# A change to a kernel

A Trainium2 kernel in raw Bass. Each change is traced through the code before it is run; then its result is given, and at the end why.

## The inputs

From the reference program:

~~~python
D_MODEL = 1024
BATCH = 1
SEQ = 2048
DEPTH = 1
CHUNK = 64
N_META = 16
Q_BLOCK = 128
MIX_WIDTH = D_MODEL
EPS = 1e-6
NEG = -1e30
DA_HEADS = 4
DA_WIDTH = MIX_WIDTH // 2
DA_V_DIM = DA_WIDTH // DA_HEADS
DA_HEAD_DIM = DA_V_DIM // 2
DA_QK = DA_HEADS * 2 * DA_HEAD_DIM
MLA_HEADS = 4
MLA_WIDTH = MIX_WIDTH - DA_WIDTH
MLA_V = MLA_WIDTH // MLA_HEADS
MLA_NOPE = 128
MLA_ROPE = 64
MLA_Q_RANK = D_MODEL // 4
MLA_KV_RANK = D_MODEL // 8
ROPE_THETA = 10000.0
IN_SIZES = (DA_QK, DA_QK, DA_WIDTH, MLA_Q_RANK, MLA_KV_RANK, MLA_ROPE)
IN_WIDTH = sum(IN_SIZES)
IN_SPLITS = tuple(int(s) for s in np.cumsum(IN_SIZES)[:-1])
D_FF = 4 * D_MODEL
kernel_name = "hymba_diffattn_mla_sandwich_block"
_drawn_inputs = setup_inputs
def setup_inputs(seed: int = 0) -> dict:
    key = jax.random.key(seed)
    ks = jax.random.split(key, 24)
    f32 = jnp.float32
    def nrm(k, shape, scale):
        return jax.random.normal(k, shape, f32) * scale
    def gain(k, shape):
        return 1.0 + 0.02 * jax.random.normal(k, shape, f32)
    return {
        "x": nrm(ks[0], (BATCH, SEQ, D_MODEL), 1.0),
        "meta_tokens": nrm(ks[1], (N_META, D_MODEL), 1.0),
        "g_attn_pre": gain(ks[2], (DEPTH, D_MODEL)),
        "w_in": nrm(ks[3], (DEPTH, D_MODEL, IN_WIDTH), D_MODEL ** -0.5),
        "da_lambda_q1": nrm(ks[4], (DEPTH, DA_HEAD_DIM), 0.1),
        "da_lambda_k1": nrm(ks[5], (DEPTH, DA_HEAD_DIM), 0.1),
        "da_lambda_q2": nrm(ks[6], (DEPTH, DA_HEAD_DIM), 0.1),
        "da_lambda_k2": nrm(ks[7], (DEPTH, DA_HEAD_DIM), 0.1),
        "g_da_sub": gain(ks[8], (DEPTH, DA_V_DIM)),
        "g_mla_q": gain(ks[9], (DEPTH, MLA_Q_RANK)),
        "w_mla_q_up": nrm(ks[10], (DEPTH, MLA_Q_RANK, MLA_HEADS * (MLA_NOPE + MLA_ROPE)), MLA_Q_RANK ** -0.5),
        "g_mla_kv": gain(ks[11], (DEPTH, MLA_KV_RANK)),
        "w_mla_kv_up": nrm(ks[12], (DEPTH, MLA_KV_RANK, MLA_HEADS * (MLA_NOPE + MLA_V)), MLA_KV_RANK ** -0.5),
        "w_o": nrm(ks[13], (DEPTH, MIX_WIDTH, D_MODEL), MIX_WIDTH ** -0.5),
        "g_attn_post": gain(ks[14], (DEPTH, D_MODEL)),
        "g_mlp_pre": gain(ks[15], (DEPTH, D_MODEL)),
        "w_ff1": nrm(ks[16], (DEPTH, D_MODEL, D_FF), D_MODEL ** -0.5),
        "w_ff2": nrm(ks[17], (DEPTH, D_FF, D_MODEL), D_FF ** -0.5),
        "g_mlp_post": gain(ks[18], (DEPTH, D_MODEL)),
    }
def setup_inputs(seed=0):
    import zlib
    import numpy as np
    out = dict(_drawn_inputs(seed))
    spreads = {}
    factors = {'g_da_sub': 26.389,
     'g_mla_q': 8.0,
     'g_mla_kv': 8.0,
     'g_attn_post': 10.396,
     'g_mlp_pre': 38.593,
     'g_mlp_post': 62.882,
     'da_lambda_k1': 4.626,
     'da_lambda_q2': 4.882}
    for name, (base, spread) in spreads.items():
        noise = np.random.default_rng([zlib.crc32(name.encode()), seed]).standard_normal(out[name].shape)
        drawn = base * np.exp(spread * noise) if base else spread * noise
        out[name] = __import__('jax').numpy.asarray(drawn.astype(out[name].dtype))
    for name, factor in factors.items():
        out[name] = (out[name] * factor).astype(out[name].dtype)
    return out
~~~

## The kernel

This version passes the check below. Parts that the changes do not touch are left out, as marked.

~~~python
import math
from contextlib import ExitStack
import numpy as np
import concourse.bass as bass
from concourse import mybir
F32 = mybir.dt.float32
F32R = mybir.dt.float32r
ALU = mybir.AluOpType
ACT = mybir.ActivationFunctionType
AX = mybir.AxisListType
P = 128
D = 1024
# ... lines 13 to 16 left out
NT = SEQ // P
KD = D // P
# ... lines 19 to 21 left out
DA_H, DA_HD, DA_V = 4, 64, 128
# ... lines 23 to 32 left out
LP = 2176
# ... lines 34 to 45 left out
def aligned(nc, ctx, name, shape, dt=F32, side="left"):
    n = math.prod(shape[1:])
    tile = ctx.enter_context(nc.sbuf_tensor(name, [shape[0], n + -n % (P if n >= P else 32)], dt, side=side))[:, 0:n]
    names = ["a", "b", "c", "d"][:len(shape) - 1]
    return tile if len(names) == 1 else tile.rearrange(f"p ({' '.join(names)}) -> p {' '.join(names)}", **dict(zip(names, shape[1:])))
class Memory:
    def __init__(self, nc, ctx, used):
        self.nc, self.ctx, self.used, self.sems = nc, ctx, used, []
# ... lines 54 to 56 left out
    def sb(self, name, shape, dt=F32):
        return aligned(self.nc, self.ctx, name, shape, dt)
    def ps(self, name, cols=512):
        return self.ctx.enter_context(self.nc.psum_tensor(name, [P, cols], F32))
    def sem(self, name):
        self.sems.append(self.nc.alloc_semaphore(name))
        return self.sems[-1]
class Programs:
    def sync(self, program):
        self.sp = program
# ... lines 67 to 87 left out
        for sem in self.stored:
            engine.wait_ge(sem, 32 * 2 * DA_W // P)
def in_proj(nc, io, scr, u_hi, u_lo, ident, g_col, eps, cv_w, up, shared):
# ... lines 91 to 95 left out
    with ExitStack() as ctx:
        mem = Memory(nc, ctx, io.used)
# ... lines 98 to 114 left out
        sums_ready, hi_ready, lo_ready = (mem.sem(f"qk_{s}_ready") for s in ("sums", "hi", "lo"))
# ... lines 116 to 125 left out
        stage = Programs()
        @stage.sync
        def _(sp):
            def load(n):
                if n >= NX:
                    sp.wait_ge(xn_ready, n - NX + 1)
                r0, rows = TILES[n]
                sp.dma_start(xt[0:rows, n % NX, :], io.meta if n == 0 else io.x[0, r0 - META:r0 - META + rows, :]).then_inc(x_loaded[n % NX], 16)
# ... lines 134 to 192 left out
        def _(act):
# ... lines 194 to 205 left out
            def split(m, u):
                act.wait_ge(w_gained, m + 1)
                if not (isinstance(m, int) and m < FIRST):
                    act.wait_ge(sums_ready, NQ * FIRST - 1 if isinstance(m, int) and m == FIRST else NQ * (m - 1))
                act.activation(weights(w_hi, u), w_raw[:, u], ACT.Copy).then_inc(w_hi_ready, 1)
# ... lines 211 to 250 left out
        def _(dve):
# ... lines 252 to 265 left out
            def split(m, u):
                dve.wait_ge(w_hi_ready, m + 1)
                dve.tensor_tensor(weights(w_lo, u), w_raw[:, u], f32(weights(w_hi, u)), ALU.subtract).then_inc(w_lo_ready, 1)
# ... lines 269 to 303 left out
        def _(pe):
# ... lines 305 to 313 left out
            def sums(bank, u, c0, n):
# ... lines 315 to 319 left out
            def product(m, u):
                pe.wait_ge(w_lo_ready, m + 1)
                for q, (c0, n) in enumerate(EVEN_CHUNKS):
                    if isinstance(m, int) and m == FIRST:
                        pe.wait_ge(lo_ready, NQ * FIRST - (1 if q == 0 else 0))
                    else:
                        pe.wait_ge(lo_ready, NQ * (m - 1) + q + 1)
                    sums(ps[q], u, c0, n)
# ... lines 328 to 351 left out
def cv_proj(nc, io, scr, u_hi, u_lo, ident, g_col, eps, cv_w, up, shared, ahead):
    W = CV_W
    NP = 4
    with ExitStack() as ctx:
        mem = Memory(nc, ctx, io.used)
# ... lines 357 to 373 left out
        sums_ready, ssq_ready, root_ready, rstd_ready = (mem.sem(f"cv_{s}_ready") for s in ("sums", "ssq", "root", "rstd"))
# ... lines 375 to 381 left out
        stage = Programs()
# ... lines 383 to 430 left out
        def _(act):
            def split(g):
                if g >= NP:
                    act.wait_ge(w_gained, 1)
                    if g < 2 * NP - 1:
                        act.wait_ge(w_read, g - NP + 1)
                    else:
                        act.wait_ge(sums_ready, N)
                q = g % NP
                act.activation(quarter_of(w_hi, q), cv_w[:, q * KP:(q + 1) * KP], ACT.Copy).then_inc(w_hi_ready, 1)
# ... lines 441 to 481 left out
        def _(dve):
            def split(g):
                q = g % NP
                dve.wait_ge(w_hi_ready, g + 1)
                dve.tensor_tensor(quarter_of(w_lo, q), cv_w[:, q * KP:(q + 1) * KP], f32(quarter_of(w_hi, q)),
                                  ALU.subtract).then_inc(w_lo_ready, 1)
# ... lines 488 to 527 left out
        def _(pe):
            def product(m):
                c0, rows = TILES[m % N]
                if m >= N + 2:
                    pe.wait_ge(v_copied, m - 1 - N)
                elif m >= 2:
                    pe.wait_ge(cn_ready, m - 1)
                for k in range(KD):
                    if m % N == 0 and k % KP == 0:
                        pe.wait_ge(w_lo_ready, NP * (m // N) + k // KP + 1)
                    for i, (a, w) in enumerate(((u_hi, w_hi), (u_hi, w_lo), (u_lo, w_hi))):
                        t = pe.matmul(ps[m % 2][0:rows, :], a[:, k, c0:c0 + rows], quarter_of(w, k // KP)[:, k % KP],
                                      start=(k == 0 and i == 0), stop=(k == KD - 1 and i == 2))
                    if m == N - 1 and k % KP == KP - 1 and k < KD - 1:
                        t.then_inc(w_read, 1)
                t.then_inc(sums_ready, 1)
# ... lines 544 to 580 left out
    sb = lambda name, shape: aligned(nc, ctx, f"up_{name}", shape, side="right")
# ... lines 582 to 607 left out
def mla_up(nc, io, scr, ident, up, ahead, shared):
    KQ = QR // P
    NPC = SEQ // 512
    with ExitStack() as ctx:
        mem = Memory(nc, ctx, io.used)
# ... lines 613 to 625 left out
        NB = 8
# ... lines 627 to 630 left out
        sums_ready, rot_ready, fold_hi_ready = (mem.sem(f"mu_{s}_ready") for s in ("sums", "rot", "fold_hi"))
# ... lines 632 to 647 left out
        bank, first_banks = NB // 2, []
# ... lines 649 to 675 left out
        stage = Programs()
# ... lines 677 to 817 left out
    sb = lambda name, shape, dt: aligned(nc, ctx, f"ahead_{name}", shape, dt)
# ... lines 819 to 867 left out
def attention(nc, io, scr, ident, ahead, latent):
# ... lines 869 to 872 left out
    with ExitStack() as ctx:
        mem = Memory(nc, ctx, io.used)
# ... lines 875 to 882 left out
        NTB = 3
# ... lines 884 to 893 left out
        ps_t = [mem.ps(f"da_ps_t{i}") for i in range(NTB)]
# ... lines 895 to 950 left out
        def head_steps():
            steps = []
            for p, rows_part in enumerate(row_steps(row_steps([])[1])[0]):
# ... lines 954 to 957 left out
                done = 0
# ... lines 959 to 983 left out
            return [("product" if t < tiles_of(g) else "out", b, g) + ((t,) if t < tiles_of(g) else ())
                    for b, g in groups for t in range(tiles_of(g) + 1)]
# ... lines 986 to 1010 left out
        stage = Programs()
# ... lines 1012 to 1114 left out
        def _(dve):
            def chunk(h, n, pair, u):
# ... lines 1117 to 1128 left out
                nth = sum(1 for m in range(n) if chunks[m][:2] == (i, c))
# ... lines 1130 to 1182 left out
        def _(pe):
# ... lines 1184 to 1210 left out
            def product(h, g, t, **at):
                n, rows_of = kt_base[g] + t, key_cols(t)[1]
                pe.wait_ge(copied, NKT * h + n + 1)
                if t == 0:
                    pe.wait_ge(v_loaded[0], 32 * (h + 1))
                    if not (isinstance(h, int) and h == 0 and g == 0):
                        pe.wait_ge(o_copied, NG * h + g)
                elif t % 4 == 1 and t > 1:
                    pe.wait_ge(v_loaded[t // 4], 16 * (h + 1))
                c0 = P * first_tile(g, t)
                pe.matmul(ps_o[:, c0:512], v_meta[:, :] if t == 0 else v[:, t - 1], pT[0:rows_of, n % NPT, c0:512],
                          start=t == 0, stop=t == tiles_of(g) - 1).then_inc(pv_done, 1)
# ... lines 1223 to 1226 left out
class MixStart:
    W_AHEAD = 4
    def __init__(self, nc, mem, ctx, wide, latent):
# ... lines 1230 to 1244 left out
        with ExitStack() as place:
            place.enter_context(nc.psum_tensor("mix_ps_filler", [P, D], F32))
# ... lines 1247 to 1256 left out
def latent_attention(nc, io, scr, ident, work, ahead, mix):
# ... lines 1258 to 1260 left out
    with ExitStack() as ctx:
        mem = Memory(nc, ctx, io.used)
# ... lines 1263 to 1270 left out
        NTB = 3
# ... lines 1272 to 1283 left out
        ps_t = [mem.ps(f"ml_ps_t{i}") for i in range(NTB)]
# ... lines 1285 to 1333 left out
        def head_steps():
            steps = []
            for p, rows_part in enumerate(row_steps(row_steps([])[1])[0]):
# ... lines 1337 to 1340 left out
                done = 0
# ... lines 1342 to 1362 left out
            return [("product" if t < tiles_of(g) else "out", b, g) + ((t,) if t < tiles_of(g) else ())
                    for b, g in groups for t in range(tiles_of(g) + 1)]
# ... lines 1365 to 1388 left out
        stage = Programs()
# ... lines 1390 to 1512 left out
        def _(dve):
            def chunk(h, n, pair, u):
# ... lines 1515 to 1523 left out
                nth = n - first_chunk(i)
# ... lines 1525 to 1578 left out
        def _(pe):
# ... lines 1580 to 1607 left out
            def product(h, g, t, **at):
# ... lines 1609 to 1636 left out
KH = KD // 2
KINDS = ("p1", "p5", "p6", "p3", "p7", "p2", "p4")
# ... lines 1639 to 1650 left out
def moving_source(io, scr, g, kind):
    if kind in SUMS:
        return scr.t[g, SUMS[kind]]
    return quarter(io, scr, g, *{"p1": (0, 0), "p2": (1, 0), "p3": (1, 1)}[kind])
class Ring:
# ... lines 1656 to 1676 left out
        return self.tile[self.slot("moving", g, kind)][:, :, :]
    def load(self, sp, source, *name):
        slot = self.slot(*name)
        sp.dma_start(self.tile[slot][:, :, :], source).then_inc(self.loaded[slot], 16)
# ... lines 1681 to 1691 left out
def load_last_quarter(sp, io, scr, ring, g):
    done = ring.sums_before(g)
# ... lines 1694 to 1697 left out
def make_sum(dve, ring, g, i):
    done = ring.sums_before(g)
# ... lines 1700 to 1713 left out
def stationary_tiles(nc, mem):
    raw = Arrays()
    raw.tile = mem.sb("st_raw", [P, 2, 2, KD, P])
    raw.loaded = [mem.sem(f"st_raw_loaded{u}") for u in range(2)]
    return raw
def load_stationary(sp, io, scr, raw, n):
    u, g = n % 2, group_of(n)
    at = n - first_of(g)
    for r in range(2):
# ... lines 1723 to 1728 left out
        sp.dma_start(raw.tile[:, u, r], src).then_inc(raw.loaded[u], 16)
class First:
    def __init__(self, nc, mem, mix):
        self.mv_hi, self.mv_lo, self.st_hi, self.st_lo = {}, {}, {}, {}
        for k in KINDS[:2]:
            self.mv_hi[k], self.mv_lo[k] = (mem.sb(f"ff_mv_{s}_{k}", [P, KH, 512], F32R) for s in ("hi", "lo"))
# ... lines 1735 to 1740 stand in the diff
        self.ps_r = mem.ps("ff_ps_r")
        mem.ps("ff_ps_m0_place", D)
        self.ps_m = [mix.ps_m0, mem.ps("ff_ps_m1", D)]
# ... lines 1744 to 1749 stand in the diff
    def sums(self):
        return {"p5": self.ps_r[:, :], "p6": self.ps_m[0][:, 512:D], "p7": self.ps_m[1][:, 0:512], "p3": self.ps_m[1][:, 512:D]}
    def wait_stored(self, engine, *which):
        for sems in which:
            for sem in sems:
                engine.wait_ge(sem, 16 * NT // 2)
def mix_out(nc, io, scr, work, ident, ring, raw, early, mix):
    with ExitStack() as ctx:
        mem = Memory(nc, ctx, io.used)
        xres, hn = work[:, 0:2], work[:, 2:4]
        w_hi, w_lo = (had + [rest[:, k] for k in range(KD - len(had))] for had, rest in
                      ((had, mem.sb(f"mo_w_{s}", [P, KD - len(had), D], F32R)) for s, had in (("hi", mix.w_hi), ("lo", mix.w_lo))))
        ones = mix.v_raw[:, 2 * KD]
        g_post = mix.o_out[:, :, :].rearrange("p a n -> p (a n)")
        y = mix.y
        y_hi, y_lo = [mix.y_hi, mix.y_hi_second], [mix.y_lo, mem.sb("mo_y_lo", [P, KD, P], F32R)[:, :, :]]
        sq = y_rstd = early.pieces[:, 3 * D:3 * D + DA_H * P]
        h = early.pieces[:, 0:2 * D].rearrange("p (u n) -> p u n", u=2)
        eps = mem.sb("mo_eps", [P, 1])
        g_pre = mem.sb("mo_g_pre", [P, KD])
        u_out = early.pieces[:, 2 * D:3 * D].rearrange("p (k t) -> p k t", k=KD)
        stat = mem.sb("mo_stat", [P, 2, 6])
        ps_r, ps_m = early.ps_r, early.ps_m
        ps_t = mem.ps("mo_ps_t", D)
        const_loaded, const_set = mem.sem("mo_const_loaded"), mem.sem("mo_const_set")
# ... lines 1775 to 1779 left out
        post_ready, h_ready, hn_ready, hT_ready = (mem.sem(f"mo_{s}_ready") for s in ("post", "h", "hn", "hT"))
        u_ready = mem.sem("mo_u_ready")
        h_stored, u_stored = early.h_stored, early.u_stored
        sums = {k: bank.rearrange("p (k c) -> p k c", k=KH) for k, bank in early.sums().items()}
# ... lines 1784 to 1790 left out
                body(s, s % 2, s // 2, s < NT, True, False)
        FIRST_SUM = 9
# ... lines 1793 to 1799 stand in the diff
                sp.dma_start(xres[:, u], flat(io.x[:, ds(t * P, P), :])).then_inc(x_loaded[u], 16)
            def store_u(t, u):
                hold(sp, u_ready, t + 1)
                sp.dma_start(scr.u[:, :, ds(t * P, P)], u_out).then_inc(u_stored[u], 16)
            sp.dma_start(g_pre[:, :], io.g_mlp_pre).then_inc(const_loaded, 16)
            for sem in mix.o_stored:
                sp.wait_ge(sem, 16 * 2 * MLA_H)
            sp.dma_start(g_post, io.g_attn_post.broadcast_to([P, D])).then_inc(const_loaded, 16)
# ... lines 1808 to 1812 left out
            def body(s, u, nth, prep, post, first):
# ... lines 1814 to 1820 left out
                if isinstance(s, int) and s == FIRST_SUM + 5:
                    sp.wait_ge(ring.t_made, 3)
                    sp.wait_ge(ring.t_stored, 16)
                    sp.wait_ge(early.mv_lo_ready, 2)
# ... lines 1825 to 1835 left out
                if isinstance(s, int) and s in QUARTER_AT:
                    for v in range(2):
                        sp.wait_ge(u_stored[v], 16 * len(range(v, QUARTER_TILES[s], 2)))
                    i = QUARTER_AT.index(s)
                    ring.load(sp, quarter(io, scr, 0, *((0, 0), (0, 1), (1, 1))[i]), "sum", 0, i)
                if isinstance(s, int) and s == NT:
                    store_sum(sp, scr, ring, 0, "p4")
# ... lines 1843 to 1848 stand in the diff
            pool.memset(ones[:, :], 1.0 / DA_V).then_inc(const_set, 1)
            pool.memset(eps[:, :], EPS).then_inc(const_set, 1)
            def body(s, u, nth, prep, post, first):
                if not post:
                    return
                if not first:
                    pool.wait_ge(hT_ready, s - 3)
                pool.wait_ge(stat_step, 6 * (s - 1))
                pool.nop(nofuse=True)
                pool.tensor_scalar(hn[:, u], h[:, u], stat[:, u, 5:6], 1.0, ALU.mult, ALU.mult).then_inc(hn_ready, 1)
            steps(pool, body)
        @stage.scalar
        def _(act):
            act.wait_ge(const_set, 2)
            def split_w(k):
                if k >= 4:
                    act.wait_ge(w_loaded[k % 4], 16)
                act.activation(w_hi[k], work[:, k % 4], ACT.Copy).then_inc(w_hi_ready, 1)
            def split_moving(kind, src):
                act.activation(early.mv_hi[kind][:, :, :], src, ACT.Copy).then_inc(early.mv_hi_ready, 1)
            def split_stationary(kind, src):
                act.activation(early.st_hi[kind][:, :, :], src, ACT.Copy).then_inc(early.st_hi_ready, 1)
# ... lines 1871 to 1877 left out
            def body(s, u, nth, prep, post, first):
                if post:
                    act.wait_ge(mix_ready, s - 1)
                    rstd(ps_m[u][:, :], s, u, 0)
                if prep:
                    act.wait_ge(y_loaded[u], 16 * nth + 16)
                    act.activation(sq[:, :].rearrange("p (f t) -> p f t", f=DA_H), y[:, u, 0:DA_H], ACT.Square).then_inc(sq_ready, 1)
                if isinstance(s, int) and s == NT + 1:
# ... lines 1886 to 1891 stand in the diff
                if prep:
# ... lines 1893 to 1897 left out
                    act.activation(y_hi[u], y[:, u], ACT.Copy).then_inc(y_hi_ready, 1)
# ... lines 1899 to 1901 left out
                if isinstance(s, int) and s == FIRST_SUM + 2:
                    ring.wait_loaded(act, "sum", 0, 0)
                    split_moving("p1", ring.tile[0][:, :, :])
                    act.wait_ge(raw.loaded[0], 32)
                    split_stationary("p1", raw.tile[:, 0, 0, 0:KH])
                if isinstance(s, int) and s == FIRST_SUM + 3:
                    act.wait_ge(ring.t_made, 1)
                    split_moving("p5", ring.tile[0][:, :, :])
                if isinstance(s, int) and s == NT:
# ... lines 1911 to 1916 stand in the diff
                    split_stationary("p3", sums["p3"])
            steps(act, body)
        @stage.vector
        def _(dve):
            def split_w(k):
                dve.wait_ge(w_hi_ready, k + 1)
                dve.tensor_tensor(w_lo[k], work[:, k % 4], f32(w_hi[k]), ALU.subtract).then_inc(w_lo_ready, 1)
            def split_moving(kind, src):
                dve.wait_ge(early.mv_hi_ready, KINDS.index(kind) + 1)
                dve.tensor_tensor(early.mv_lo[kind][:, :, :], src, f32(early.mv_hi[kind][:, :, :]),
                                  ALU.subtract).then_inc(early.mv_lo_ready, 1)
            def split_stationary(kind, src):
                dve.wait_ge(early.st_hi_ready, KINDS.index(kind) + 1)
                dve.tensor_tensor(early.st_lo[kind][:, :, :], src, f32(early.st_hi[kind][:, :, :]),
                                  ALU.subtract).then_inc(early.st_lo_ready, 1)
            def body(s, u, nth, prep, post, first):
                if post:
                    if not first:
                        dve.wait_ge(h_stored[u], 16 * (nth - 1))
# ... lines 1936 to 1951 left out
                    split_moving("p1", ring.tile[0][:, :, :])
                    split_stationary("p1", raw.tile[:, 0, 0, 0:KH])
# ... lines 1954 to 1957 left out
                    split_moving("p5", ring.tile[0][:, :, :])
                a11, a12, a21, a22 = (raw.tile[:, 0, r, KH * i:KH * i + KH] for r in range(2) for i in range(2))
                if isinstance(s, int) and s == NT:
                    dve.wait_ge(raw.loaded[0], 32)
                    dve.tensor_tensor(sums["p5"], a21, a22, ALU.add).then_inc(early.sum_made, 1)
                    dve.wait_ge(early.sum_made, 1)
                    dve.tensor_tensor(sums["p6"], sums["p5"], a11, ALU.subtract).then_inc(early.sum_made, 1)
                    split_stationary("p5", sums["p5"])
                if isinstance(s, int) and s == NT + 1:
                    split_moving("p6", ring.tile[2][:, :, :])
# ... lines 1968 to 1979 stand in the diff
            steps(dve, body)
        @stage.tensor
        def _(pe):
            pe.wait_ge(const_set, 2)
            def product(u, half, blocks=range(KD)):
                cols = slice(512 * half, 512 * half + 512)
                for k in blocks:
                    m = mix.three_terms(pe, ps_m[1 - u][:, cols], (y_hi[1 - u], y_lo[1 - u]), (w_hi[k], w_lo[k]), k, cols)
                return m
            def first_tile():
                product(1, 1, range(mix.W_AHEAD))
# ... lines 1991 to 2002 stand in the diff
                has_product = not isinstance(s, int) or 1 <= s <= NT
# ... lines 2004 to 2014 left out
                if has_product:
                    first = isinstance(s, int) and s == 1
                    product(u, 1, range(mix.W_AHEAD, KD) if first else range(KD)).then_inc(mix_ready, 1)
                if isinstance(s, int) and s == NT + 1:
# ... lines 2019 to 2024 stand in the diff
                        pe.wait_ge(u_ready, s - 2)
                    for k in range(KD):
                        m = pe.transpose(ps_t[:, k * P:(k + 1) * P], hn[:, u, k * P:(k + 1) * P], ident[:, :])
# ... lines 2028 to 2045 stand in the diff
        stat = mem.sb("ff_stat", [P, 2, 3, 2])
        g_post = ring.tile[0][:, 0:2, :]
        junk = ring.tile[1]
        last_sum = {"c11": ring.tile[0][:, 2, :], "c21": ring.tile[0][:, 3, :]}
        last_h = {name: ring.tile[2][:, i, :] for i, name in enumerate(PIECES)}
        ps_x = [early.ps_x, mem.ps("ff_ps_x1")]
        ps_w, ps_z = early.ps_m[0][:, 0:512], mem.ps("ff_ps_z")
        ps_sum = early.sums()
# ... lines 2054 to 2060 stand in the diff
        stored, added, totalled, out_added = ({s: [mem.sem(f"ff_{what}_{s}_{u}") for u in range(2)] for s in PIECES}
                                              for what in ("stored", "added", "totalled", "out_added"))
        eps_set, gain_loaded, last_loaded = (mem.sem(f"ff_{s}") for s in ("eps_set", "gain_loaded", "last_loaded"))
        sq_ready, mean_ready, log_ready, rstd_ready, normed = (mem.sem(f"ff_{s}") for s in ("sq_ready", "mean_ready", "log_ready", "rstd_ready", "normed"))
        all_made = len(KINDS) * len(GROUPS)
        NFIN = len(PIECES)
        LAST_ORDER = ("c11", "c12", "c21", "c22")
# ... lines 2068 to 2074 left out
        def done(kind, n):
            if kind == "p1":
                return 7 * n if n else 1
            if kind == "p4":
                return 7 * n + (8 if n < LAST else 7)
            return 7 * n - 1 + {"p5": 3, "p6": 4, "p3": 5, "p7": 6, "p2": 7}[kind]
# ... lines 2081 to 2092 left out
        def nth(n, first=0):
# ... lines 2094 to 2115 left out
        stage = Programs()
        @stage.sync
        def _(sp):
# ... lines 2119 to 2138 left out
            def load_moving(g, kind):
                i = KINDS.index(kind)
                if i >= 3:
                    sp.wait_ge(mv_lo_ready, moving_count(KINDS[i - 3], g))
                ring.load(sp, moving_source(io, scr, g, kind), "moving", g, kind)
# ... lines 2144 to 2154 left out
            def middle(n):
                if n + 1 in ring.JOBS:
# ... lines 2157 to 2159 left out
                    early.wait_stored(sp, early.u_stored)
# ... lines 2161 to 2170 left out
                if n == SUMMED + 1:
                    sp.wait_ge(mv_lo_ready, all_made)
                    sp.dma_start(g_post, io.g_mlp_post.broadcast_to([P, D]).rearrange("p (h n) -> p h n", h=2)).then_inc(gain_loaded, 16)
                    early.wait_stored(sp, early.h_stored)
                    for name in last_sum:
                        sp.wait_ge(added[name][LAST % 2], nth(LAST - GROUPS[-1], PLAIN))
# ... lines 2177 to 2184 stand in the diff
                if n >= 0 and n + 2 <= LAST:
                    load_raw(n + 2)
                quarters(n)
                store("c12", n)
# ... lines 2189 to 2199 left out
            for name in PIECES:
                for u in range(2):
                    sp.wait_ge(out_added[name][u], nth(LAST - 1 - (LAST - 1 - u) % 2, SUMMED))
# ... lines 2203 to 2233 left out
        def _(act):
            def split(kind, n):
                if kind in ps_sum:
                    act.wait_ge(sum_made, sum_count("p3", n))
                else:
                    act.wait_ge(raw.loaded[n % 2], 2 * nth(n))
                if n:
                    act.wait_ge(product_done, done(kind, n - 1))
                act.activation(st_hi[kind][:, :, :], stationary(kind, n % 2), ACT.Copy).then_inc(st_hi_ready, 1)
            def moving(kind, g):
                if (kind, g) == ("p7", 0):
                    act.wait_ge(ring.t_made, 2)
                else:
                    ring.wait_loaded(act, "moving", g, kind)
                if g:
                    act.wait_ge(product_done, done(kind, first_of(g) - 1))
                act.activation(mv_hi[kind][:, :, :], ring.of(g, kind), ACT.Copy).then_inc(mv_hi_ready, 1)
            def take(kind, n, tile, bank, taken, free=None):
                act.wait_ge(product_done, done(kind, n))
                if free is not None and n:
                    act.wait_ge(free, n)
                act.activation(tile, bank[:, :], ACT.Copy).then_inc(taken, 1)
            def then(kind, n):
                if n < LAST:
                    split(kind, n + 1)
                if ends(n) and kind in KINDS[:3]:
                    moving(kind, group_of(n) + 1)
# ... lines 2261 to 2285 left out
                act.activation(stat[:, u, 2, r0:r1], stat[:, u, 1, r0:r1], ACT.Exp, scale=-0.5).then_inc(rstd_ready, 1)
            act.wait_ge(eps_set, 1)
# ... lines 2288 to 2306 stand in the diff
                if starts(n):
                    moving("p3", group_of(n))
                piece_free(act, "c21", n - 1)
                take("p4", n - 1, piece["c21"][1 - u], ps_x[1 - u], c21_taken)
                split("p4", n)
                if starts(n):
                    moving("p7", group_of(n))
# ... lines 2314 to 2336 left out
        def _(dve):
            def made_sums(n):
                u = n % 2
                dve.wait_ge(raw.loaded[u], 2 * nth(n))
                if n:
                    dve.wait_ge(st_lo_ready, split_count("p7", n - 1))
                a11, a12, a21, a22 = (raw.tile[:, u, r, KH * h:KH * h + KH] for r in range(2) for h in range(2))
                to = {k: stationary(k, u) for k in ps_sum}
                dve.tensor_tensor(to["p5"], a21, a22, ALU.add).then_inc(sum_made, 1)
                dve.tensor_tensor(to["p7"], a11, a21, ALU.subtract).then_inc(sum_made, 1)
                dve.wait_ge(sum_made, sum_count("p5", n))
                dve.tensor_tensor(to["p6"], to["p5"], a11, ALU.subtract).then_inc(sum_made, 1)
                dve.wait_ge(sum_made, sum_count("p6", n))
                dve.tensor_tensor(to["p3"], a12, to["p6"], ALU.subtract).then_inc(sum_made, 1)
            def split(kind, n):
                dve.wait_ge(st_hi_ready, split_count(kind, n))
                dve.tensor_tensor(st_lo[kind][:, :, :], stationary(kind, n % 2), f32(st_hi[kind][:, :, :]),
                                  ALU.subtract).then_inc(st_lo_ready, 1)
            def moving(kind, g):
                dve.wait_ge(mv_hi_ready, moving_count(kind, g))
                dve.tensor_tensor(mv_lo[kind][:, :, :], ring.of(g, kind), f32(mv_hi[kind][:, :, :]),
                                  ALU.subtract).then_inc(mv_lo_ready, 1)
            def then(kind, n):
                if n < LAST:
                    split(kind, n + 1)
                if ends(n) and kind in KINDS[:3]:
                    moving(kind, group_of(n) + 1)
# ... lines 2364 to 2368 left out
            def add(name, n, a, b, ready):
                piece_free(dve, name, n)
                dve.tensor_tensor(piece[name][n % 2], a[:, :], b[:, :], ALU.add).then_inc(ready, 1)
# ... lines 2372 to 2377 left out
            def scale(n, names, r0, r1):
# ... lines 2379 to 2381 left out
                for name in names:
                    row, half = int(name[1]) - 1, int(name[2]) - 1
                    c = piece[name][u]
                    dve.scalar_tensor_tensor(out=c, in0=c, scalar=stat[:, u, 2, row:row + 1], in1=g_post[:, half, :],
                                             op0=ALU.mult, op1=ALU.mult).then_inc(normed, 1)
            def gain(name):
                if name in last_sum:
                    dve.wait_ge(last_total, 1 + int(name[1]) - 1)
                else:
                    dve.wait_ge(totalled[name][LAST % 2], nth(LAST, SUMMED))
                dve.tensor_tensor(gained[name][:, :], piece[name][LAST % 2], g_post[:, int(name[2]) - 1, :], ALU.mult).then_inc(last_gained, 1)
            def put(i):
                name = LAST_ORDER[i]
                row = int(name[1]) - 1
                dve.wait_ge(rstd_ready, LAST - SUMMED + row + 1)
# ... lines 2397 to 2416 stand in the diff
                if starts(n):
                    moving("p2", group_of(n))
# ... lines 2419 to 2427 stand in the diff
                    if n - back in ring.JOBS:
# ... lines 2429 to 2432 left out
                dve.wait_ge(u3_taken, n + 1)
                add("c22", n, u3, s5, c22_made)
# ... lines 2435 to 2442 stand in the diff
                    mean(n - 1, 0, 2)
                dve.wait_ge(product_done, done("p2", n))
                add("c11", n, ps_z, s1, c11_made)
                then("p2", n)
                hidden("c11", n, c11_made)
                if starts(n):
                    moving("p4", group_of(n))
# ... lines 2450 to 2453 left out
            dve.tensor_tensor(piece["c11"][LAST % 2], piece["c11"][LAST % 2], last_sum["c11"], ALU.add).then_inc(last_total, 1)
# ... lines 2455 to 2457 left out
            dve.wait_ge(product_done, done("p4", LAST))
            piece_free(dve, "c21", LAST)
            dve.tensor_tensor(piece["c21"][LAST % 2], ps_x[LAST % 2][:, :], last_sum["c21"], ALU.add).then_inc(last_total, 1)
# ... lines 2461 to 2466 left out
        def _(pe):
            def product(kind, n, bank, start, stop):
                pe.wait_ge(st_lo_ready, split_count(kind, n))
                if n == first_of(group_of(n)):
                    pe.wait_ge(mv_lo_ready, moving_count(kind, group_of(n)))
                for k in range(KH):
                    for i, (w, a) in enumerate(((st_hi, mv_hi), (st_hi, mv_lo), (st_lo, mv_hi))):
                        m = pe.matmul(bank[:, :], w[kind][:, k], a[kind][:, k], start=start and k == 0 and i == 0,
                                      stop=stop and k == KH - 1 and i == 2, skip_group_check=True)
                m.then_inc(product_done, 1)
            def last_of_x(n):
                pe.wait_ge(u3_taken, n + 1)
                product("p4", n, ps_x[n % 2], False, True)
            for n in range(LAST + 1):
                x = ps_x[n % 2]
                if n >= 2:
                    pe.wait_ge(c21_taken, n - 1)
                if n:
                    product("p1", n, x, True, True)
# ... lines 2486 to 2493 stand in the diff
                product("p7", n, x, False, True)
                if n:
                    pe.wait_ge(c11_made, n)
                product("p2", n, ps_z, True, True)
# ... lines 2498 to 2511 left out
def build(nc, ins, out):
    io, scr = Arrays(), Arrays()
    (io.x, io.meta, io.g_attn_pre, io.w_in, io.lam_q1, io.lam_k1, io.lam_q2, io.lam_k2, io.g_da_sub, io.g_mla_q,
     io.w_q_up, io.g_mla_kv, io.w_kv_up, io.w_o, io.g_attn_post, io.g_mlp_pre, io.w_ff1, io.w_ff2, io.g_mlp_post,
     io.ident, io.trig_tm, io.trig_fm, io.bias) = ins
    io.out, io.used = out, []
    (scr.qk_hi, scr.qk_lo, scr.c_hi, scr.c_lo, scr.v, scr.latent, scr.mq, scr.mqr, scr.w_vo, scr.yT, scr.u, scr.t, scr.hid,
     scr.acc) = (nc.dram_tensor(f"scr_{n}", s, F32).ap() for n, s in SCRATCH.items())
    with ExitStack() as ctx:
        mem = Memory(nc, ctx, io.used)
        ident = mem.sb("ident", [P, P])
        edge = ctx.enter_context(nc.sbuf_tensor("right_edge", [P, 88], F32, side="right"))
        ahead_ctx = ctx.enter_context(ExitStack())
        with ExitStack() as up_ctx:
            up = up_weights(nc, mem, up_ctx, edge)
            with ExitStack() as in_ctx:
                early = Memory(nc, in_ctx, io.used)
                with ExitStack() as place:
                    wide = aligned(nc, place, "wide", [P, 4, LP], F32R)
# ... lines 2531 to 2542 left out
        with ExitStack() as mix_ctx:
# ... lines 2544 to 2579 left out
            work = aligned(nc, mix_ctx, "work", [P, DA_H, D], side="right")
            mix = MixStart(nc, mix_mem, mix_ctx, wide, latent)
            second = latent_attention(nc, io, scr, ident, work, ahead, mix)
            ahead_ctx.close()
            ring, raw, early = Ring(nc, mem), stationary_tiles(nc, mem), First(nc, mem, mix)
            early.more_moving(wide)
# ... lines 2586 to 2592 stand in the diff
                second.sp(sp)
                mixing.sp(sp)
                forward.sp(sp)
# ... lines 2596 to 2650 left out
~~~

## The check

Each version is built for the chip and then run in the instruction-level simulator with its race detector on. The run must end, and the outputs must be finite and agree with the reference within bounds. A version can fail by a data race, a semaphore race, a deadlock, NaN or inf, wrong values, a read of memory that it has not written, or a refusal by the build. The simulator fills memory that was never written with NaN and refuses most reads of bytes that still belong to an earlier tile. The race detector takes semaphore waits and drains, with what follows from them, as order. Queue order serves between TensorE's matmuls and transposes, except in the row-tile case below; on another engine it does not order a compute instruction's write after an earlier compute instruction's read, whatever the distance. It also counts as data races, when nothing orders them, two engines on one PSUM bank and 32-partition quadrant, reads included; two matmuls from different row tiles of one tiling mode into one bank and quadrant; and two Pool instructions in which different Q7 cores both read or both write the same 16 partitions, the cores being counted from each operand's start partition. A wait on an engine's compute instruction covers its earlier compute instructions. Most reads of SBUF or PSUM bytes last written under another tensor's name are refused, padding included.

## Change 1, to the kernel above

~~~diff
--- before.py
+++ after.py
@@ -1735,6 +1735,7 @@
             self.st_hi[k], self.st_lo[k] = (mem.sb(f"ff_st_{s}_{k}", [P, KH, P], F32R) for s in ("hi", "lo"))
         self.mv_hi_ready, self.mv_lo_ready, self.st_hi_ready, self.st_lo_ready, self.sum_made, self.product_done = (
             mem.sem(f"ff_{s}") for s in ("mv_hi_ready", "mv_lo_ready", "st_hi_ready", "st_lo_ready", "sum_made", "product_done"))
+        self.s1_taken, self.s5_taken = (mem.sem(f"ff_{s}_taken") for s in ("s1", "s5"))
         self.pieces = mem.sb("ff_pieces", [P, 8 * 512])
         self.h_stored, self.u_stored = ([mem.sem(f"ff_{s}_stored{u}") for u in range(2)] for s in ("h", "u"))
         self.ps_x = mem.ps("ff_ps_x0")
@@ -1744,6 +1745,7 @@
     def more_stationary(self, nc, ctx):
         for k in KINDS[2:4]:
             self.st_hi[k], self.st_lo[k] = (aligned(nc, ctx, f"ff_st_{s}_{k}", [P, KH, P], F32R) for s in ("hi", "lo"))
+        self.s1, self.s5 = (aligned(nc, ctx, f"ff_{s}", [P, 512]) for s in ("s1", "s5"))
     def more_moving(self, wide):
         for i, k in enumerate(KINDS[2:4]):
             self.mv_hi[k], self.mv_lo[k] = (wide[:, 2 * i + j, 0:4 * 512].rearrange("p (k n) -> p k n", k=KH) for j in range(2))
@@ -1793,7 +1795,14 @@
         QUARTER_AT = (FIRST_SUM, FIRST_SUM + 2, FIRST_SUM + 3)
         QUARTER_TILES = {FIRST_SUM: NT // 4, FIRST_SUM + 2: NT // 2, FIRST_SUM + 3: NT // 2}
         SUM_AT = (FIRST_SUM + 3, FIRST_SUM + 4, FIRST_SUM + 4, FIRST_SUM + 6)
+        def gain_u(dve, s, u, nth):
+            dve.wait_ge(hT_ready, s - 1)
+            if not (isinstance(s, int) and s == 2):
+                dve.wait_ge(u_stored[1 - u], 16 * (nth - 1 + u))
+            dve.tensor_tensor(u_out, ps_t[:, :].rearrange("p (k t) -> p k t", k=KD),
+                              g_pre[:, :].unsqueeze(2).broadcast_to([P, KD, P]), ALU.mult).then_inc(u_ready, 1)
         stage = Programs()
+        stage.gain_last_u = lambda dve: gain_u(dve, NT + 1, (NT + 1) % 2, (NT + 1) // 2)
         @stage.sync
         def _(sp):
             def load_x(t, u):
@@ -1843,6 +1852,9 @@
                     sp.wait_ge(ring.t_stored, 16 * 4)
                     ring.load(sp, moving_source(io, scr, 0, "p3"), "moving", 0, "p3")
             steps(sp, body)
+            for i, kind in ((3, "p2"), (4, "p4")):
+                sp.wait_ge(early.mv_lo_ready, i)
+                ring.load(sp, moving_source(io, scr, 0, kind), "moving", 0, kind)
             store_u(NT - 1, (NT - 1) % 2)
         @stage.gpsimd
         def _(pool):
@@ -1886,6 +1898,8 @@
                     act.wait_ge(ring.t_made, 3)
                     split_moving("p6", ring.tile[2][:, :, :])
                     split_stationary("p6", sums["p6"])
+                    act.wait_ge(early.product_done, 1)
+                    act.activation(early.s1[:, :], early.ps_x[:, :], ACT.Copy).then_inc(early.s1_taken, 1)
                 if post:
                     act.wait_ge(h_ready, s - 1)
                     rstd(h[:, u], s, u, 3)
@@ -1911,6 +1925,8 @@
                     act.wait_ge(early.sum_made, 2)
                     split_stationary("p5", sums["p5"])
                 if isinstance(s, int) and s == NT + 1:
+                    act.wait_ge(early.product_done, 2)
+                    act.activation(early.s5[:, :], ps_m[0][:, 0:512], ACT.Copy).then_inc(early.s5_taken, 1)
                     ring.wait_loaded(act, "moving", 0, "p3")
                     split_moving("p3", ring.tile[0][:, :, :])
                     act.wait_ge(early.sum_made, 4)
@@ -1968,12 +1984,10 @@
                     split_stationary("p6", sums["p6"])
                     dve.tensor_tensor(sums["p7"], a11, a21, ALU.subtract).then_inc(early.sum_made, 1)
                     dve.tensor_tensor(sums["p3"], a12, sums["p6"], ALU.subtract).then_inc(early.sum_made, 1)
-                if post:
-                    dve.wait_ge(hT_ready, s - 1)
-                    if not (isinstance(s, int) and s == 2):
-                        dve.wait_ge(u_stored[1 - u], 16 * (nth - 1 + u))
-                    dve.tensor_tensor(u_out, ps_t[:, :].rearrange("p (k t) -> p k t", k=KD),
-                                      g_pre[:, :].unsqueeze(2).broadcast_to([P, KD, P]), ALU.mult).then_inc(u_ready, 1)
+                    split_moving("p3", ring.tile[0][:, :, :])
+                    split_stationary("p3", sums["p3"])
+                if post and not (isinstance(s, int) and s == NT + 1):
+                    gain_u(dve, s, u, nth)
                 if isinstance(s, int) and s == 0:
                     for k in range(mix.W_AHEAD, KD):
                         split_w(k)
@@ -1991,12 +2005,12 @@
                 for k in range(mix.W_AHEAD, KD):
                     pe.wait_ge(w_lo_ready, k + 1)
                     product(1, 0, (k,))
-            def first_product(kind, bank):
+            def first_product(kind, bank, start=True):
                 pe.wait_ge(early.mv_lo_ready, KINDS.index(kind) + 1)
                 pe.wait_ge(early.st_lo_ready, KINDS.index(kind) + 1)
                 for k in range(KH):
                     for i, (w, a) in enumerate(((early.st_hi, early.mv_hi), (early.st_hi, early.mv_lo), (early.st_lo, early.mv_hi))):
-                        m = pe.matmul(bank, w[kind][:, k], a[kind][:, k], start=k == 0 and i == 0, stop=k == KH - 1 and i == 2,
+                        m = pe.matmul(bank, w[kind][:, k], a[kind][:, k], start=start and k == 0 and i == 0, stop=k == KH - 1 and i == 2,
                                       skip_group_check=True)
                 m.then_inc(early.product_done, 1)
             def body(s, u, nth, prep, post, first):
@@ -2019,6 +2033,8 @@
                     first_product("p1", early.ps_x[:, :])
                     pe.wait_ge(post_ready, NT - 1)
                     first_product("p5", ps_m[0][:, 0:512])
+                    pe.wait_ge(early.s1_taken, 1)
+                    first_product("p6", early.ps_x[:, :], start=False)
                 if post:
                     pe.wait_ge(hn_ready, s - 1)
                     if not (isinstance(s, int) and s == 2):
@@ -2028,18 +2044,19 @@
                     m.then_inc(hT_ready, 1)
             steps(pe, body)
     return stage
-def mlp(nc, io, scr, ring, raw, early, wide):
+def mlp(nc, io, scr, ring, raw, early, wide, mixing):
     NFF1 = first_of(FF1_GROUPS)
     PLAIN, SUMMED = first_of(FF1_GROUPS + 1), first_of(len(GROUPS) - 1)
     LAST = first_of(len(GROUPS)) - 1
     with ExitStack() as ctx:
         mem = Memory(nc, ctx, io.used)
         mv_hi, mv_lo, st_hi, st_lo = early.mv_hi, early.mv_lo, early.st_hi, early.st_lo
-        mem.sb("ff_st_p6_p3", [P, 4 * KH * P])
+        mem.sb("ff_st_p6_p3_s1_s5", [P, 4 * KH * P + 2 * 512])
         for k in KINDS[4:]:
             mv_hi[k], mv_lo[k] = (mem.sb(f"ff_mv_{s}_{k}", [P, KH, 512], F32R) for s in ("hi", "lo"))
             st_hi[k], st_lo[k] = (mem.sb(f"ff_st_{s}_{k}", [P, KH, P], F32R) for s in ("hi", "lo"))
-        s1, s5, u2, u3 = (mem.sb(f"ff_{s}", [P, 512]) for s in ("s1", "s5", "u2", "u3"))
+        s1, s5 = early.s1, early.s5
+        u2, u3 = (mem.sb(f"ff_{s}", [P, 512]) for s in ("u2", "u3"))
         piece = {s: [early.pieces[:, 1024 * i + 512 * u:1024 * i + 512 * u + 512] for u in range(2)] for i, s in enumerate(PIECES)}
         eps = mem.sb("ff_eps", [P, 1])
         sq = mem.sb("ff_sq", [P, 2, 2, 2])
@@ -2054,7 +2071,8 @@
         st_hi_ready, st_lo_ready, sum_made = early.st_hi_ready, early.st_lo_ready, early.sum_made
         mv_hi_ready, mv_lo_ready = early.mv_hi_ready, early.mv_lo_ready
         product_done = early.product_done
-        s1_taken, s5_taken, u2_taken, u3_taken, c21_taken = (mem.sem(f"ff_{s}_taken") for s in ("s1", "s5", "u2", "u3", "c21"))
+        s1_taken, s5_taken = early.s1_taken, early.s5_taken
+        u2_taken, u3_taken, c21_taken = (mem.sem(f"ff_{s}_taken") for s in ("u2", "u3", "c21"))
         c11_made, c12_made, c22_made = (mem.sem(f"ff_{s}_made") for s in ("c11", "c12", "c22"))
         last_total, last_gained, last_put, last_stored = (mem.sem(f"ff_last_{s}") for s in ("total", "gained", "put", "stored"))
         hid_ready = mem.sem("ff_hid_ready")
@@ -2177,8 +2195,6 @@
                         sp.dma_start(last_sum[name], piece_place(scr.acc, name, LAST)).then_inc(last_loaded, 16)
                     for name in PIECES:
                         sp.dma_start(last_h[name], piece_place(io.out[0], name, LAST)).then_inc(last_loaded, 16)
-            for kind in ("p2", "p4"):
-                load_moving(0, kind)
             for n in range(PLAIN + 1):
                 if n:
                     store("c21", n - 1)
@@ -2288,19 +2304,17 @@
             for n in range(LAST + 1):
                 u = n % 2
                 if n == 0:
-                    take("p1", 0, s1[:, :], ps_x[0], s1_taken)
-                    take("p5", 0, s5[:, :], ps_w, s5_taken)
                     moving("p7", 0)
                     split("p7", 0)
                     take("p6", 0, u2[:, :], ps_x[0], u2_taken)
                     moving("p2", 0)
                     split("p2", 0)
-                    for kind in ("p1", "p4", "p5", "p6", "p3"):
-                        split(kind, 0 if kind == "p4" else 1)
+                    split("p1", 1)
+                    split("p4", 0)
                     take("p7", 0, u3[:, :], ps_x[0], u3_taken)
                     moving("p4", 0)
-                    split("p7", 1)
-                    split("p2", 1)
+                    for kind in ("p5", "p6", "p3", "p7", "p2"):
+                        split(kind, 1)
                     continue
                 take("p1", n, s1[:, :], ps_x[u], s1_taken, c11_made)
                 then("p1", n)
@@ -2397,20 +2411,32 @@
                 dve.wait_ge(last_gained, GAIN_ORDER.index(name) + 1)
                 dve.scalar_tensor_tensor(out=piece[name][LAST % 2], in0=gained[name][:, :], scalar=stat[:, LAST % 2, 2, row:row + 1],
                                          in1=last_h[name], op0=ALU.mult, op1=ALU.add).then_inc(last_put, 1)
+            def first_c12():
+                dve.wait_ge(product_done, done("p3", 0))
+                dve.wait_ge(u2_taken, 1)
+                add("c12", 0, ps_w, u2, c12_made)
             for n in range(LAST + 1):
                 u = n % 2
                 if n == 0:
-                    for kind in KINDS[3:6]:
-                        moving(kind, 0)
-                        split(kind, 0)
-                if n < LAST:
+                    moving("p7", 0)
+                    split("p7", 0)
+                    mixing.gain_last_u(dve)
+                    moving("p2", 0)
+                    split("p2", 0)
+                    first_c12()
+                    split("p1", 1)
+                    moving("p4", 0)
+                if n and n < LAST:
                     made_sums(n + 1)
-                then("p1", n)
+                if n:
+                    then("p1", n)
                 if starts(n):
                     moving("p3", group_of(n))
                 if n:
                     hidden("c21", n - 1, c21_taken)
                 split("p4", n)
+                if n == 0:
+                    made_sums(1)
                 if starts(n):
                     moving("p7", group_of(n))
                 then("p5", n)
@@ -2419,9 +2445,10 @@
                 then("p6", n)
                 if n in ring.JOBS:
                     make_sum(dve, ring, ring.JOBS[n], 0)
-                dve.wait_ge(product_done, done("p3", n))
-                dve.wait_ge(u2_taken, n + 1)
-                add("c12", n, ps_w, u2, c12_made)
+                if n:
+                    dve.wait_ge(product_done, done("p3", n))
+                    dve.wait_ge(u2_taken, n + 1)
+                    add("c12", n, ps_w, u2, c12_made)
                 then("p3", n)
                 hidden("c12", n, c12_made)
                 for back, i in ((0, 1), (1, 2), (2, 3)):
@@ -2435,8 +2462,6 @@
                 if n == LAST:
                     scale(n - 1, PIECES[2:4], 0, 2)
                     gain("c12")
-                if n == 0:
-                    moving("p4", 0)
                 then("p7", n)
                 hidden("c22", n, c22_made)
                 if SUMMED < n < LAST:
@@ -2486,8 +2511,8 @@
                     last_of_x(n - 1)
                     pe.wait_ge(c12_made, n)
                     product("p5", n, ps_w, True, True)
-                pe.wait_ge(s1_taken, n + 1)
-                product("p6", n, x, False, True)
+                    pe.wait_ge(s1_taken, n + 1)
+                    product("p6", n, x, False, True)
                 pe.wait_ge(s5_taken, n + 1)
                 product("p3", n, ps_w, False, True)
                 pe.wait_ge(u2_taken, n + 1)
@@ -2586,7 +2611,7 @@
             with ExitStack() as place:
                 early.more_stationary(nc, place)
             mixing = mix_out(nc, io, scr, work, ident, ring, raw, early, mix)
-        forward = mlp(nc, io, scr, ring, raw, early, wide)
+        forward = mlp(nc, io, scr, ring, raw, early, wide, mixing)
         with nc.Block() as block:
             @block.sync
             def _(sp):
~~~

### Trace

1. Hunks in order.
- `First`: semaphores `s1_taken`, `s5_taken`. `more_stationary`: tiles `ff_s1`, `ff_s5`, [P, 512] each.
- `mix_out`: helper `gain_u`, and `stage.gain_last_u` for s = NT+1 = 17. SP loads moving p2 and p4 before `store_u(NT - 1, ...)`.
- ACT at s = 17: copies `ps_x` to s1 and `ps_m[0][:, 0:512]` to s5.
- DVE at s = 17: splits p3 (moving and stationary); the last gain leaves this body.
- PE at s = 17: `first_product("p6", ps_x, start=False)` before the last transposes.
- `mlp`: placeholder grown by 1024 floats; s1, s5 and their semaphores reused; SP p2/p4 loads removed; ACT, DVE and PE trip 0 reordered; DVE calls `mixing.gain_last_u`. `build` passes `mixing`.

2. Product counts. PE increments `product_done` for p1, p5, p6: 1, 2, 3. `done("p6", 0)` = -1+4 = 3, and p3, p7, p2 give 4, 5, 6. p1 of trip 1 is 7 and p4 of trip 0 is 8. The ACT waits 1 and 2 match p1 and p5. The counts hold.

3. Can p6 overwrite p1 before s1 has it? `pe.wait_ge(early.s1_taken, 1)` stands before p6, and p6 has no start flag, so it adds to p1's bits. In `mlp`, p3 goes onto `ps_w` only after `s5_taken` 1. Both copies read banks that PE leaves alone until then.

4. Deadlock at s = 17? ACT waits for p1, whose splits were made at FIRST_SUM+2. p5's splits exist by s = 16, and `post_ready` 15 belongs to tile 14. DVE's p6 split needs ACT's p6 split, which precedes the s1 copy. DVE's p3 split needs ACT's p3 split, which needs `sum_made` 4, incremented by DVE just before, and the p3 ring load, issued earlier on SP. The printed waits show no cycle.

5. SP loads. The old `load_moving` waited for the counts of `KINDS[i - 3]`: p2 (i=5) for p6, count 3; p4 (i=6) for p3, count 4. The literals 3 and 4 agree. mv_lo 4 comes from DVE before the deferred gain, so `store_u` is reached. Its `hold` on `u_ready` 16 is met by `gain_last_u`. One property changes: formerly the p2 load followed `store_u`, hence followed the last gain; now it does not.

6. s1 and s5 bytes. `place` closes before `mix_out`, so these tiles lie under the first allocations of `mix_out`, the `mo_w_hi` rest. In floats: st p6/p3 at 0–2048, s1/s5 at 2048–3072, within w_hi. ACT writes them after `act.wait_ge(mix_ready, s - 1)` = 16, the last mixing product. The writing and reading name is `ff_s1`/`ff_s5` throughout. No stale read there.

7. PSUM of `ps_t`: `ff_ps_x1` and `ff_ps_z` may take the banks of `mo_ps_t`, which the deferred gain still reads. The first write to `ps_z` is p2, behind `st_lo_ready` for p2, which DVE makes after `gain_last_u`. p1 of trip 1 comes later on PE. That lifetime is protected.

8. The gain also reads `g_pre`, an SBUF tile of `mix_out`'s closed context. Which `mlp` tile lies there? With four ahead blocks (`W_AHEAD = 4`, `work[:, k % 4]` from k = 4), `mix_out` floats from the common base are:
- `mo_w_hi` 0–4096, `mo_w_lo` 4096–8192, `mo_y_lo` 8192–9216;
- `mo_eps` 9216–9248 (padded to 32), `mo_g_pre` 9248–9280, `mo_stat` 9280–9312.

`mlp`, new:
- placeholder 0–3072;
- p7: mv_hi 3072–5120, mv_lo 5120–7168, st 7168–8192;
- p2: mv_hi 8192–10240, mv_lo 10240–12288.

So `mv_hi["p2"]` covers `mo_g_pre` and `mo_stat`. Before the change the placeholder ended at 2048, p2's mv_hi was 7168–9216, ending exactly where `mo_eps` begins, and mv_lo (DVE) covered the constants.

9. Is ACT's write of `mv_hi["p2"]` ordered after DVE's read of `g_pre`? ACT trip 0 runs `moving("p7", 0)`, `split("p7", 0)`, `take("p6", 0, ...)`, `moving("p2", 0)`. Their waits:
- `t_made` 2, from DVE's body at s = FIRST_SUM + 4, and `sum_made` for the p3 sum, from DVE's s = 17 body: both before the gain;
- `product_done` 3: p6, which PE issues before the last transposes, while the gain waits for `hT_ready` 16 from those transposes;
- the p2 load: issued after `mv_lo_ready` 3, before `store_u`, so no longer behind `u_ready` 16.

None of them follows from `gain_last_u`. DVE's own `moving("p2", 0)` sits after the gain, but it only makes mv_lo; ACT's mv_hi precedes it. A write by ACT and a read by DVE on floats 9248–9256 are unordered. The Trainium skill's architecture page says engines run in parallel and meet only through semaphores.

10. `mo_stat` has the same trouble: Pool reads `stat[:, u, 5:6]` for the last `hn`, and `hn_ready` reaches ACT through no printed wait before `moving("p2", 0)`. That is a second unordered pair.

11. Could the layout escape this? The overlap rests on both contexts starting at one base, which the placeholder in `mlp` needs in order to cover `ff_st_*`, and on the length of `mix.w_hi`, whose making is left out but which `range(mix.W_AHEAD, KD)` indicates is 4. With those the overlap is exact in bytes: 9248×4 lies within 8192×4 to 10240×4.

12. Remaining places. Trip 0 on DVE: `first_c12` reads `ps_w` after p3 and `u2_taken`. `made_sums(1)` waits for `split_count("p7", 0)`, which DVE made first. ACT's `split("p1", 1)` precedes DVE's. `split("p4", 0)` on DVE follows ACT's. `piece_free` is left out. Capacity does not grow, as 1024 floats leave `mlp`'s later tiles and enter the placeholder.

13. Weighing: products, PSUM handovers and queue order hold. The fault is the shift of p2's mv_hi onto `mo_g_pre`/`mo_stat` together with the early p2 load, while the last gain moves into `mlp`. If ACT wrote first, the gain would read another tile's bytes. The missing order itself holds on every schedule, so a data race is the forecast.

Verdict before the run: it fails with a data race (chance of passing: 17 in 100).

### Result

The version failed with a data race.

~~~text
RaceCondition: Single-core race (core 0)
WRITE(ff_mv_hi_p2) without proper synchronization with prior op READ(mo_g_pre) which is DVE instruction #2177, but this WRITE is only synchronized with DVE instructions through #2172.
Prior Instruction I-16712 : DVE TensorTensor wait:S[ff_u_stored0]>=128 out=[dt.float32@ff_pieces_set+2048:[[4096, 128], [1, 1024]]] in=[dt.float32@mo_ps_t_set:[[1024, 128], [1, 1024]], dt.float32@mo_g_pre_set:[[32, 128], [1, 8], [0, 128]]] op=AluOpType.mult  update:S[mo_u_ready]++1
Current Instruction I-12608 : ACT Activation wait:S[ring_loaded2]>=32 out=[dt.float32r@ff_mv_hi_p2_set:[[2048, 128], [1, 2048]]] in=[dt.float32@ring2_set:[[2048, 128], [1, 2048]], 0, 1, 0] func=ActivationFunctionType.Copy  update:S[ff_mv_hi_ready]++1
~~~

## Trying a fix

Steps 8 to 10 found it: DVE #2177, reading `mo_g_pre` and incrementing `mo_u_ready`, is `gain_last_u`; I-12608, the ACT write of `ff_mv_hi_p2`, is ordered only through #2172. ACT must wait for `u_ready` `NT`, which also covers the Pool read of `mo_stat` and ACT's own read of `mo_eps`.

~~~diff
--- before.py
+++ after.py
@@ -1804,4 +1804,5 @@
         stage = Programs()
         stage.gain_last_u = lambda dve: gain_u(dve, NT + 1, (NT + 1) % 2, (NT + 1) // 2)
+        stage.u_ready = u_ready
         @stage.sync
         def _(sp):
@@ -2308,4 +2309,5 @@
                     split("p7", 0)
                     take("p6", 0, u2[:, :], ps_x[0], u2_taken)
+                    act.wait_ge(mixing.u_ready, NT)
                     moving("p2", 0)
                     split("p2", 0)
~~~

The sixteenth `u_ready` follows the last gain, which follows the transposes, the Pool `hn` and ACT's `rstd`, so every reader of the constants precedes `mv_hi["p2"]`. No cycle appears: before the gain, DVE needs from ACT only the p7 splits, made before the new wait. No tile or count changes. The remaining risk is a second race, likely around `piece_free` or other left-out lines, that this message hid; it weighs less than the closed ordering. Chance of passing: 80 in 100.

The patched version passed the check.

The run confirms that the added wait removes the reported race; the patched version was not run on a chip. It cures the fault, and gives up the overlap of ACT's later trip-0 work, from the p2 copies on, with the last gain. "only the p7 splits" holds inside `mlp`; the gain also rests on ACT's `rstd`, through `hn_ready`. ACT's read of `mo_eps` stands in left-out lines.

## Why change 1 failed

The rule comes from the message and from the Trainium skill's architecture overview: engines run in parallel and meet only through semaphores.

In the first kernel p2's `mv_hi` ended below the constants, and its load was issued behind `store_u`, whose `hold(sp, u_ready, t + 1)` waited for the last gain.

A chip could multiply by activations instead of gains (not run).

The trace in hindsight. Step 9 decided it, on the byte sums of step 8, and it names the pair that the message prints.

Step 10 is likely false where it says "That is a second unordered pair". It overlooks the printed `act.wait_ge(eps_set, 1)` before ACT's loop. If Pool sets `eps_set`, as it sets `eps` in `mix_out`, that wait also covers Pool's earlier read of `stat`. The setter stands in left-out lines; in the patched version the new wait orders this pair too.

Step 11 rests on the unprinted length of `mix.w_hi`; the message bears out the overlap, not each offset. The run of the patched version bears out, in the simulator, the PSUM, product-count and s1/s5 steps, since those lines are unchanged.

To carry over. When a stage's last instruction moves into the next stage, list every tile it still reads or writes and recompute which next-stage tile lies there. Then check that the first write to those bytes, on its own engine or another, is ordered after that instruction by a wait or an explicit drain or by what follows from them (between TensorE's matmuls and transposes queue order serves, except in the row-tile case), especially where a load was moved ahead of the wait that covered it.
